# A change to a kernel

A Trainium2 kernel in raw Bass. Each change is traced through the code before it is run; then its result is given, and at the end why.

## The inputs

From the reference program:

~~~python
D_MODEL = 1024
BATCH = 1
SEQ = 512
DEPTH = 2
HEAD_DIM = 64
D_MIX = D_MODEL
N_HEADS_FOX = D_MIX // (2 * HEAD_DIM)
N_HEADS_DIL = D_MIX // (2 * HEAD_DIM)
D_FOX = N_HEADS_FOX * HEAD_DIM
D_DIL = N_HEADS_DIL * HEAD_DIM
N_IN = 4 * D_FOX + N_HEADS_FOX + 4 * D_DIL
PLE_DIM = 256
ROPE_THETA = 500000.0
ROPE_DIM = HEAD_DIM // 4
DILATED_PATTERNS = ((128, 1), (512, 4), (2048, 16))
BLOCK = 128
EPS = 1e-6
NEG = -1e30
FORGET_BIAS_INIT = 3.0
CHUNK = 64
N_MEM = 256
D_MIX_2 = D_MODEL
D_A = D_MIX_2 // 2
D_B = D_MIX_2 - D_A
HGRN_KDIM = 128
HGRN_HEADS = D_A // HGRN_KDIM
HGRN_VDIM = D_A // HGRN_HEADS
POOL_WINDOWS = (2, 4, 8, 16)
POOL_GROUPS = len(POOL_WINDOWS)
POOL_CH = D_B // POOL_GROUPS
D_IN = 4 * D_A + D_B
D_FF = ((8 * D_MODEL // 3) + 127) // 128 * 128
XA_HEADS = 4
XA_HEAD_DIM = D_MODEL // XA_HEADS
_drawn_inputs = setup_inputs
def setup_inputs(seed=0):
    out = dict(first_inputs(seed))
    for name, value in second_inputs(seed + 1).items():
        if name != "x":
            out[name + "_2"] = value
    return out
def setup_inputs(seed=0):
    import zlib
    import numpy as np
    out = dict(_drawn_inputs(seed))
    spreads = {}
    factors = {'b_f': 40.952,
     'qk_norm_g': 3.672,
     'ple_norm_g': 3.472,
     'xa_norm_2': 5.451,
     'mem_norm_2': 3.752}
    for name, (base, spread) in spreads.items():
        noise = np.random.default_rng([zlib.crc32(name.encode()), seed]).standard_normal(out[name].shape)
        drawn = base * np.exp(spread * noise) if base else spread * noise
        out[name] = __import__('jax').numpy.asarray(drawn.astype(out[name].dtype))
    for name, factor in factors.items():
        out[name] = (out[name] * factor).astype(out[name].dtype)
    return out
~~~

## The kernel

This version passes the check below. Parts that the changes do not touch are left out, as marked.

~~~python
from contextlib import ExitStack
import numpy as np
import concourse.bass as bass
from concourse import mybir
F32 = mybir.dt.float32
F32R = mybir.dt.float32r
I32 = mybir.dt.int32
U8 = mybir.dt.uint8
ALU = mybir.AluOpType
ACT = mybir.ActivationFunctionType
AX = mybir.AxisListType
P = 128
DEPTH = 2
SEQ = 512
NT = SEQ // P
D = 1024
KD = D // P
# ... lines 18 to 20 left out
HEAD = 64
# ... lines 22 to 34 left out
BLK = 2048
# ... lines 36 to 71 left out
    after = (s > t).astype(np.float32)
# ... lines 73 to 86 left out
        self.sem, self.base = sem, base
    def at(self, n):
        return self.sem, self.base + n
# ... lines 90 to 130 left out
class Weights:
    def __init__(self, sig, raw, hi, lo, dram):
        self.raw, self.hi, self.lo, self.dram = raw, hi, lo, dram
        self.loaded = [sig(f"w_loaded{i}", 0) for i in range(2)]
        self.hi_done, self.lo_done, self.used = sig("w_hi_done", 0), sig("w_lo_done", 0), sig("w_used", 0)
        self.next, self.hi_next, self.lo_next = 0, 0, 0
# ... lines 137 to 142 left out
    def sums(self, pool, g, free):
        raw = self.raw[g % 2]
        a12, a11, a22, a21 = (raw[:, j * 512:(j + 1) * 512] for j in range(4))
        s3, s2, s4 = (self.S[:, j * 512:(j + 1) * 512] for j in range(3))
        pool.wait_ge(*self.loaded[g % 2].at(16 * (g // 2 + g % 2)))
        pool.wait_ge(*free)
# ... lines 149 to 154 left out
        pool.tensor_tensor(s4, s2, a12, ALU.add).then_inc(self.summed.sem, 1)
    def hi_first(self, act, g):
# ... lines 157 to 159 left out
        act.wait_ge(*self.used.at(g - 1))
        act.activation(self.hi[g % 2][:, 0:1536], self.raw[g % 2][:, 0:1536], ACT.Copy).then_inc(self.hi_first_done.sem, 1)
    def hi_rest(self, act, g):
        act.wait_ge(*self.summed.at(self.paired[g] + 1))
        act.activation(self.hi2[g % 2][:], self.S[:], ACT.Copy)
        act.activation(self.hi[g % 2][:, 1536:], self.raw[g % 2][:, 1536:], ACT.Copy).then_inc(self.hi_done.sem, 1)
# ... lines 166 to 177 left out
        at = ("a12", "a11", "a22", "s1", "s3", "s2", "s4").index(name)
# ... lines 179 to 183 left out
    def load_piece(self, sp, j):
        part = slice(j * 512, (j + 1) * 512)
        sp.dma_start(self.raw[0][:, part], self.dram[0][:, part]).then_inc(self.piece_loaded[j].sem, 16)
        self.next = 1
# ... lines 188 to 204 left out
    def load_upto(self, sp, end):
        for g in range(self.next, min(end, BLOCKS)):
            if g >= 2:
                sp.wait_ge(*self.lo_done.at(g - 1))
            sp.dma_start(self.raw[g % 2][:], self.dram[g]).then_inc(self.loaded[g % 2].sem, 16)
        self.next = max(self.next, min(end, BLOCKS))
    def split_hi(self, act, g):
# ... lines 212 to 216 left out
        if g >= 2:
            act.wait_ge(*self.used.at(g - 1))
        act.activation(self.hi[g % 2][:], self.raw[g % 2][:], ACT.Copy).then_inc(self.hi_done.sem, 1)
    def split_lo(self, dve, g):
        if g >= BLOCKS or g < self.lo_next:
            return
        assert g == self.lo_next, g
        self.lo_next += 1
        dve.wait_ge(*self.hi_done.at(g + 1))
        dve.tensor_tensor(self.lo[g % 2][:], self.raw[g % 2][:], self.hi[g % 2][:], ALU.subtract).then_inc(self.lo_done.sem, 1)
# ... lines 227 to 237 left out
    def wait_used(self, eng, g):
        eng.wait_ge(*self.used.at(g + 1))
# ... lines 240 to 246 left out
def tokens_block(pe, w, g, u, half, outs, nt=NT, ready=None, before=None):
# ... lines 248 to 256 left out
    last.then_inc(w.used.sem, 1)
def features_block(pe, w, g, u, outs, ready=None, chunk_done=None, hooks={}):
# ... lines 259 to 267 left out
    last.then_inc(w.used.sem, 1)
class Feed:
    def __init__(self, sig, k, u=None, gain=None, opening=False):
# ... lines 271 to 274 left out
    def split_hi(self, act, c):
        act.wait_ge(*self.x.at(c + 1))
        act.activation(self.u[0][:, c, :], self.k.XT[:, c, :], ACT.Copy, scale=self.gain(c)).then_inc(self.hi.sem, 1)
    def square(self, act, c):
# ... lines 279 to 281 left out
        to = self.square_of(c)
        act.activation(to[:], self.k.XT[:, c, :], ACT.Square).then_inc(self.squared.sem, 1)
# ... lines 284 to 287 left out
    def split_lo(self, dve, c):
        dve.wait_ge(*self.hi.at(c + 1))
        dve.scalar_tensor_tensor(self.u[1][:, c, :], self.k.XT[:, c, :], self.gain(c), self.u[0][:, c, :],
                                 ALU.mult, ALU.subtract).then_inc(self.lo.sem, 1)
# ... lines 292 to 300 left out
class RowNorm:
    def __init__(self, sig, k, feed, bank=7, along=True, row_bank=None, negative=False):
        self.k, self.feed, self.bank, self.negative = k, feed, bank, negative
# ... lines 304 to 336 left out
    def row(self, act):
        act.wait_ge(*self.turned.at(1))
        act.activation(self.k.R[:], self.k.PS[:, self.row_bank, :], ACT.Copy).then_inc(self.row_ready.sem, 1)
class Opening(Stage):
# ... lines 341 to 366 left out
    def scalar(self, act):
        k, m, feed = self.k, self.m, self.feed
        for c in range(KD):
# ... lines 370 to 374 left out
            act.activation(feed.u[0][:, c, :], k.XT[:, c, :], ACT.Copy, scale=feed.gain(c)).then_inc(feed.hi.sem, 1)
        for c in range(KD):
# ... lines 377 to 380 left out
            to = k.sq[c % 2] if c else k.total
            act.activation(to[:], k.XT[:, c, :], ACT.Square).then_inc(feed.squared.sem, 1)
        act.wait_ge(*self.small.at(16 * 6))
        act.activation(m.fa_both[:, :, 0:NH], m.fa_raw[:], ACT.Copy).then_inc(self.fa_hi.sem, 1)
    def vector(self, dve):
# ... lines 386 to 396 left out
        dve.tensor_tensor(m.fa_both[:, :, NH:2 * NH], m.fa_raw[:], m.fa_both[:, :, 0:NH], ALU.subtract).then_inc(self.fa_lo.sem, 1)
# ... lines 398 to 430 left out
class Residual(Stage):
    def __init__(self, sig, k, g0, u, feed, ready, aside=None, banks=(4, 5, 6, 7)):
        self.k, self.g0, self.u, self.feed, self.u_ready, self.aside, self.banks = k, g0, u, feed, ready, aside, banks
        self.first_done, self.turn, self.begun = sig("res_first", 3), None, 0
    def bank(self, c):
        return self.k.PS[:, self.banks[c] if c < 4 else c, :]
    def begin(self, pe, c):
# ... lines 438 to 445 left out
        if c == KD - 1:
            i.then_inc(self.k.w.used.sem, 1)
    def tile(self, pe, b, c):
# ... lines 449 to 457 left out
        if c == order[-1]:
            i.then_inc(w.used.sem, 1)
# ... lines 460 to 471 left out
    def vector(self, dve):
        k, feed = self.k, self.feed
        for b in range(4):
# ... lines 475 to 477 left out
            for c in (2 * b, 2 * b + 1):
# ... lines 479 to 482 left out
                dve.tensor_tensor(k.XT[:, c, :], self.bank(c), k.XT[:, c, :], ALU.add).then_inc(feed.x.sem, 1)
# ... lines 484 to 495 left out
class TurnByTiles(Stage):
# ... lines 497 to 503 left out
    def hi_of(self, act, c):
        act.wait_ge(*self.turned.at(self.place(c)))
        act.activation(self.u[0][:, c, :], self.k.PS[:, self.BANKS[c], :], ACT.Copy).then_inc(self.hi.sem, 1)
    def lo_of(self, dve, c):
        dve.wait_ge(*self.hi.at(self.place(c)))
        dve.tensor_tensor(self.u[1][:, c, :], self.k.PS[:, self.BANKS[c], :], self.u[0][:, c, :], ALU.subtract).then_inc(self.lo.sem, 1)
# ... lines 510 to 537 left out
class HeadScores:
    def __init__(self, sig, k, m, mask):
        self.PS, self.m, self.mask = k.PS, m, mask
# ... lines 541 to 543 left out
        self.at = [k.PS[:, 1, 384:512], k.PS[:, 2, 0:256], k.PS[:, 1, 0:384], k.PS[:, 0, 0:512]]
    def products(self, pe, h):
# ... lines 546 to 582 left out
class PairScores:
    def __init__(self, sig, k, m, mask):
        self.PS, self.m, self.mask = k.PS, m, mask
# ... lines 586 to 588 left out
    def at(self, odd, t):
        bank, a = ((2, 384), (0, 0), (2, 0), (0, 0))[t]
        return self.PS[:, bank + odd, a:a + (t + 1) * P]
    def product(self, pe, pair, t):
        for odd in range(2):
            rows = slice(odd * HEAD, (odd + 1) * HEAD)
            i = pe.matmul(self.at(odd, t), self.m.QP[rows, pair, t * P:(t + 1) * P], self.m.KP[rows, pair, 0:(t + 1) * P],
                          start=True, stop=True, tile_position=(odd * HEAD, 0))
        return i
    def first_product(self, pe, pair):
        if pair:
            pe.wait_ge(*self.shifted.at(2 * pair))
        self.product(pe, pair, 3)
    def next_products(self, pe, pair):
        self.product(pe, pair, 2)
        self.product(pe, pair, 0).then_inc(self.scored.sem, 1)
    def last_products(self, pe, pair):
        pe.wait_ge(*self.tops.at(pair + 1))
        self.product(pe, pair, 1).then_inc(self.scored.sem, 1)
# ... lines 608 to 646 left out
        proj.gate_piece(pe, 1)
        proj.gate_piece(pe, 2)
    def take(self, act, proj):
        self.exps(act, 0)
        self.exps(act, 1)
        proj.silu(act, 2)
class HeadsProjection(Stage):
    def __init__(self, sig, k, m, g0, u, layer, dilated, scores, opening, rows=None, u_ready=None, mixed=None, rows_free=None):
        self.k, self.m, self.g0, self.u, self.layer, self.dilated = k, m, g0, u, layer, dilated
        self.scores, self.opening, self.rows, self.u_ready, self.mixed, self.rows_free = scores, opening, rows, u_ready, mixed, rows_free
        self.z_out, self.sq_done, self.mean_ready = sig("heads_z_out_ff_products", 2 * NT), sig("heads_sq_done_w_hi_first", 2), sig("heads_mean_ready_w_lo_first", 2)
# ... lines 658 to 664 stand in the diff
            self.fa_ln, self.lf_ready, self.cum_done = sig("heads_fa_ln", 1), sig("heads_lf_ready", 1), sig("heads_cum_done", 1)
            self.cum_copied, self.cum_moved = sig("heads_cum_copied", 2), sig("heads_cum_moved", 32)
        self.qk_ready = [(self.even_copied, 2), (self.odd_copied, 2)] + ([] if dilated else [(self.cum_moved, 32)])
        self.gains = (2, 3) if dilated else (0, 1)
        self.angles = Angles(sig, m, opening) if dilated and layer == 0 else None
    def sync(self, sp):
        m = self.m
        self.k.w.load_upto(sp, self.g0 + 6)
        if not self.dilated:
            sp.wait_ge(*self.rows_set.at(2))
            sp.wait_ge(*self.cum_copied.at(2))
# ... lines 676 to 678 left out
    def gpsimd(self, pool):
        m = self.m
        if not self.dilated:
            pool.wait_ge(*self.rows_free[0].at(self.rows_free[1]))
            pool.memset(m.QT[HEAD:HEAD + 2, :, :], 1.0).then_inc(self.rows_set.sem, 1)
            pool.memset(m.KT[HEAD:HEAD + 2, :, :], 1.0).then_inc(self.rows_set.sem, 1)
    def heads(self, j, odd):
        if self.dilated:
# ... lines 687 to 691 left out
    def scalar(self, act):
        k, m, w, g0 = self.k, self.m, self.k.w, self.g0
        def rows_of(bank, t):
            return k.PS[:, bank + t, :]
        def take(j):
            w.wait_used(act, g0 + 2 * j + 1)
            for t in range(NT):
                act.activation(m.zn[j][:, t * 512:(t + 1) * 512], rows_of(4 * j, t), ACT.Copy, scale=k.rt[:, t:t + 1])\
# ... lines 700 to 708 left out
        def even_heads(j):
            act.wait_ge(*self.turned.at(j + 1))
            dst, src = self.heads(j, 0)
            act.activation(dst, src, ACT.Copy, scale=self.SCALES[j]).then_inc(self.even_copied.sem, 1)
# ... lines 713 to 722 left out
        if not self.dilated:
            act.wait_ge(*self.fa_done.at(1))
            act.activation(m.fa_rows[:], k.PS[0:2 * NH, 7, :], ACT.Copy).then_inc(self.fa_row.sem, 1)
# ... lines 726 to 733 left out
        if not self.dilated:
            act.wait_ge(*self.cum_done.at(1))
            act.activation(m.cum, k.PS[0:NH, 0, :], ACT.Copy).then_inc(self.cum_copied.sem, 1)
            act.activation(m.ncum[:], k.PS[0:NH, 0, :], ACT.Copy, scale=-1.0).then_inc(self.cum_copied.sem, 1)
# ... lines 738 to 746 left out
        for t in range(NT):
            act.activation(m.V[:, t, :], rows_of(4, t), ACT.Copy, scale=k.rt[:, t:t + 1]).then_inc(self.v_out.sem, 1)
# ... lines 749 to 754 left out
    def silu(self, act, f):
        act.wait_ge(*self.g_scaled.at(f + 1))
        act.activation(self.m.G[:, f, :], self.m.G[:, f, :], ACT.Silu).then_inc(self.g_out.sem, 1)
    def scale(self, dve, f):
# ... lines 759 to 763 left out
        dve.tensor_tensor(self.m.G[:, f, :], k.PS[:, 4 + f, :], k.R[:], ALU.mult).then_inc(self.g_scaled.sem, 1)
    def vector(self, dve):
# ... lines 766 to 774 left out
        def norm(j):
# ... lines 776 to 797 left out
            dve.sem_inc(self.normed.sem, 1)
# ... lines 799 to 820 left out
        if not self.dilated:
            dve.wait_ge(*self.fa_ln.at(1))
            dve.scalar_tensor_tensor(m.lf[:], m.fa_y[:], 0.0, m.fa_e[:], ALU.min, ALU.subtract).then_inc(self.lf_ready.sem, 1)
# ... lines 824 to 842 left out
    def first_queries(self, pe, t):
# ... lines 844 to 846 left out
        if t == NT - 1:
            i.then_inc(self.k.w.used.sem, 1)
    def tensor(self, pe):
# ... lines 850 to 857 left out
        def project(part, half, bank, before=None):
            tokens_block(pe, w, g0 + 2 * part + half, u, half, lambda t: k.PS[:, bank + t, :],
                         ready=self.u_ready if part == 0 else None, before=before)
        if self.rows:
            if g0 == 0:
# ... lines 863 to 868 left out
                i.then_inc(w.used.sem, 1)
# ... lines 870 to 930 left out
    def gate_piece(self, pe, n):
# ... lines 932 to 937 left out
        if n == 3:
            i.then_inc(self.k.w.used.sem, 1)
class Attention(Stage):
# ... lines 941 to 947 left out
    def copy_act(self, act, h):
# ... lines 949 to 952 left out
        flat = self.k.PS[:, self.TURNED:self.TURNED + banks, :].rearrange("p a n -> p (a n)")
        act.activation(self.m.PT[h % self.BUFFERS][:, 0:512 * banks], flat, ACT.Copy).then_inc(self.pt_act.sem, 1)
    def copy_dve(self, dve, h):
# ... lines 956 to 959 left out
        flat = self.k.PS[:, self.TURNED + banks:self.TURNED + 3, :].rearrange("p a n -> p (a n)")
        n = 1280 - 512 * banks
        dve.tensor_copy(self.m.PT[h % self.BUFFERS][:, 512 * banks:1280], flat[:, 0:n]).then_inc(self.pt_dve.sem, 1)
# ... lines 963 to 967 left out
    def gpsimd(self, pool):
        for pair in range(PAIRS):
# ... lines 970 to 972 left out
            wide = self.m.wide[pair % 2][:].rearrange("p (t two d) -> p t two d", two=2, d=HEAD)
            pool.tensor_copy(wide, self.m.rinv[pair % 2][:].unsqueeze(3).to_broadcast([P, NT, 2, HEAD])).then_inc(self.widened.sem, 1)
# ... lines 975 to 980 left out
    def weigh(self, dve, pair):
        dve.wait_ge(*self.spread.at(pair + 1))
        dve.wait_ge(*self.proj.g_out.at(pair + 1))
# ... lines 984 to 1002 left out
    def hi_of(self, act, pair):
        act.wait_ge(*self.mixed.at(pair + 1))
        act.activation(self.dest[0][:, self.first + pair, :], self.m.o[pair % 2][:], ACT.Copy).then_inc(self.hi.sem, 1)
    def lo_of(self, dve, pair):
        dve.wait_ge(*self.hi.at(pair + 1))
        dve.tensor_tensor(self.dest[1][:, self.first + pair, :], self.m.o[pair % 2][:], self.dest[0][:, self.first + pair, :],
                          ALU.subtract).then_inc(self.lo.sem, 1)
    def turn(self, pe, h):
# ... lines 1011 to 1014 left out
        flat = self.k.PS[:, self.TURNED:self.TURNED + 3, :].rearrange("p a n -> p (a n)")
# ... lines 1016 to 1020 left out
class HeadsAttention(Attention):
    TURNED, SPREAD, BUFFERS, COPIED = 3, 6, 2, (1, 1)
# ... lines 1023 to 1081 left out
class PairAttention(Attention):
    TURNED, SPREAD, BUFFERS, COPIED = 4, 7, 3, (2, 1)
# ... lines 1084 to 1168 left out
class PerLayer(Stage):
# ... lines 1170 to 1172 left out
        self.pair_done, self.copied = sig("ple_pair", 3), sig("ple_copied", 4)
# ... lines 1174 to 1176 left out
    def split_hi(self, act):
        act.wait_ge(*self.arrived.at(16))
        act.activation(self.m.p_hi[:], self.m.p_raw[:], ACT.Copy).then_inc(self.hi.sem, 1)
    def split_lo(self, dve):
        dve.wait_ge(*self.hi.at(1))
        dve.tensor_tensor(self.m.p_lo[:], self.m.p_raw[:], self.m.p_hi[:], ALU.subtract).then_inc(self.lo.sem, 1)
    def sync(self, sp):
        self.k.w.load_upto(sp, self.g + 3)
    def scalar(self, act):
        m = self.m
        self.k.w.split_hi(act, self.g + 1)
        for pair in range(4):
# ... lines 1189 to 1193 left out
            act.activation(m.ple[:, 2 * pair:2 * pair + 2, :], self.k.PS[:, b:b + 2, :], ACT.Copy).then_inc(self.copied.sem, 1)
    def vector(self, dve):
        self.k.w.split_lo(dve, self.g + 1)
    def tensor(self, pe):
# ... lines 1198 to 1200 left out
        for pair in range(4):
            if pair >= 2:
                pe.wait_ge(*self.copied.at(pair - 1))
# ... lines 1204 to 1207 left out
            i.then_inc((self.pair_done if pair < 3 else w.used).sem, 1)
class Gate(Stage):
    def __init__(self, sig, k, m, g0, u, feed, u_ready, rows):
        self.k, self.m, self.g0, self.u, self.feed, self.u_ready, self.rows = k, m, g0, u, feed, u_ready, rows
        self.first_done, self.scaled, self.sig_done = sig("res_first", 4), sig("gate_scaled", KD), sig("gate_sig", KD)
    def sync(self, sp):
        self.k.w.load_upto(sp, self.g0 + 6)
    def scalar(self, act):
        k = self.k
        self.rows.root(act)
        for b in range(4):
# ... lines 1219 to 1221 left out
            for c in (2 * b, 2 * b + 1):
                act.wait_ge(*self.scaled.at(c + 1))
# ... lines 1224 to 1228 left out
    def vector(self, dve):
# ... lines 1230 to 1232 left out
        for b in range(4):
# ... lines 1234 to 1236 left out
            for c in (2 * b, 2 * b + 1):
# ... lines 1238 to 1242 left out
                dve.tensor_tensor(t[:], k.PS[:, 4 + c % 4, :], k.R[:], ALU.mult).then_inc(self.scaled.sem, 1)
# ... lines 1244 to 1253 left out
    def tensor(self, pe):
        self.rows.sums(pe)
        self.u_ready(pe, KD - 1)
        for b in range(4):
            if b == 1:
                pe.wait_ge(*self.rows.row_ready.at(1))
            if b >= 2:
                pe.wait_ge(*self.scaled.at(2 * (b - 2) + 2))
            features_block(pe, self.k.w, self.g0 + b, self.u, lambda f: self.k.PS[:, 4 + (2 * b + f) % 4, :],
                           chunk_done=self.first_done, hooks={(0, KD - 1): self.rows.turn} if b == 0 else {})
class FeedForward(Stage):
    def __init__(self, sig, k, m, g0, u, u_ready, rows, feed, incoming, T, aside=None):
        self.k, self.m, self.g0, self.u, self.u_ready, self.rows, self.feed, self.aside = k, m, g0, u, u_ready, rows, feed, aside
        self.incoming, self.T = incoming, T
        self.scaled, self.silu, self.weighed, self.gated, self.h_hi, self.h_lo = (
            sig(f"ff_{n}", NCHUNK) for n in ("scaled", "silu", "weighed", "gated", "h_hi", "h_lo"))
        self.last_first = sig("ff_last_first", 0 if feed.u else 1)
# ... lines 1271 to 1277 stand in the diff
            k.w.pair(sig, self.up(c))
            k.w.pair(sig, self.gate(c))
    def up(self, c):
        return self.g0 + 3 * c - (1 if c else 0)
    def gate(self, c):
        return self.up(c) + 1
    def down(self, c):
        return self.up(c + 1) + 2 if c + 1 < NCHUNK else self.end - 1
    def sync(self, sp):
        self.k.w.load_upto(sp, self.g0 + 6)
        if self.floors:
# ... lines 1289 to 1296 left out
    B11, B12, B21, B22 = ((slice(4 * kh, 4 * kh + 4), slice(256 * th, 256 * th + 256)) for kh in range(2) for th in range(2))
    def gained_part(self, at):
        return self.m.xg[:, at[0], at[1]]
    def gpsimd(self, pool):
        w, T = self.k.w, self.T
        pool.wait_ge(*self.gained.at(4))
        pool.tensor_tensor(T.wide[:, 0], self.gained_part(self.B11), self.gained_part(self.B12), ALU.subtract).then_inc(self.t_pool.sem, 1)
        pool.wait_ge(*self.gained.at(KD))
        pool.tensor_tensor(T.wide[:, 1], self.gained_part(self.B12), self.gained_part(self.B22), ALU.subtract).then_inc(self.t_pool.sem, 1)
        for c in range(PLAIN, NCHUNK):
            w.sums(pool, self.up(c), w.lo_done.at(self.gate(c - 1) + 1) if c > PLAIN else self.rows.summed.at(1))
            w.sums(pool, self.gate(c), w.lo_done.at(self.up(c) + 1))
    def scalar(self, act):
        k, m, w, feed, T = self.k, self.m, self.k.w, self.feed, self.T
        def gained(c):
            if c == 0:
                act.wait_ge(*self.incoming.x.at(KD))
                act.wait_ge(*w.used.at(self.g0))
            act.activation(m.xg[:, c, :], k.XT[:, c, :], ACT.Copy, scale=self.incoming.gain(c)).then_inc(self.gained.sem, 1)
        def t_high(i):
            act.wait_ge(*(self.t_pool.at(i + 1) if i < 2 else self.t_dve.at(i - 1)))
            act.activation(T.hi[:, i], T.wide[:, i], ACT.Copy).then_inc(self.t_hi.sem, 1)
        def silu(c):
            act.wait_ge(*self.scaled.at(c + 1))
            act.activation(m.a[:], m.a[:], ACT.Silu).then_inc(self.silu.sem, 1)
# ... lines 1322 to 1331 stand in the diff
        self.rows.row(act)
        for c in range(4):
            gained(c)
        silu(0)
        w.split_hi(act, self.gate(1))
        for c in range(4, KD):
            gained(c)
        t_high(0)
        t_high(1)
        w.split_hi(act, self.down(0))
        t_high(2)
        high(0)
        silu(1)
        t_high(3)
        w.hi_first(act, self.up(2))
        w.hi_rest(act, self.up(2))
# ... lines 1348 to 1361 stand in the diff
            else:
                w.split_hi(act, self.down(c))
            high(c)
            if self.floors and c == 4:
                self.floors.scalar(act, 1)
        w.split_hi(act, self.end)
        if feed.u:
            for c in range(4):
                feed.split_hi(act, c)
            feed.square(act, 0)
            feed.square(act, 1)
# ... lines 1373 to 1376 left out
            feed.split_hi(act, 7)
            w.split_hi(act, self.end + 1)
            for c in range(3, KD):
                feed.square(act, c)
        else:
            for c in range(KD):
                feed.square(act, c)
    def vector(self, dve):
        k, m, w, feed, T = self.k, self.m, self.k.w, self.feed, self.T
        R = k.R[:].unsqueeze(1).to_broadcast([P, 2, SEQ])
        bank = [k.PS[:, b, 0:256] for b in range(4)]
# ... lines 1388 to 1422 stand in the diff
        def gate_plain(c):
            w.wait_used(dve, self.gate(c))
            dve.wait_ge(*self.weighed.at(c + 1))
            dve.tensor_tensor(m.h[:], k.PS[:, 2:4, :], m.a[:], ALU.mult).then_inc(self.gated.sem, 1)
        def weigh(c):
            dve.wait_ge(*self.silu.at(c + 1))
            dve.tensor_tensor(m.a[:], m.a[:], R, ALU.mult).then_inc(self.weighed.sem, 1)
        def low(c):
            dve.wait_ge(*self.h_hi.at(c + 1))
            dve.tensor_tensor(m.h_lo[c % 2][:], m.h[:], m.h_hi[c % 2][:], ALU.subtract).then_inc(self.h_lo.sem, 1)
        def add(c, pair):
            if pair < 3:
                dve.wait_ge(*self.pair_done.at(3 * c + pair + 1))
            else:
                w.wait_used(dve, self.down(c))
# ... lines 1438 to 1447 left out
        w.split_lo(dve, self.up(1))
# ... lines 1449 to 1452 left out
        w.split_lo(dve, self.gate(1))
        t_wide()
# ... lines 1455 to 1457 left out
        w.split_lo(dve, self.down(0))
        low(0)
        t_low(1)
        weigh(1)
        t_low(2)
        gate_plain(1)
        w.lo_first(dve, self.up(2))
        add(0, 0)
        w.lo_rest(dve, self.up(2))
        add(0, 1)
        low(1)
        add(0, 2)
        t_low(3)
        for c in range(PLAIN, NCHUNK):
# ... lines 1472 to 1495 stand in the diff
                w.lo_rest(dve, self.up(c + 1))
            else:
                w.split_lo(dve, self.down(c))
                add(c - 1, 0)
            add(c - 1, 1)
            low(c)
            add(c - 1, 2)
        add(NCHUNK - 2, 3)
        w.split_lo(dve, self.end)
        last = NCHUNK - 1
        if feed.u:
# ... lines 1507 to 1519 left out
        else:
# ... lines 1521 to 1525 left out
            for c in (KD - 2, KD - 1):
                if c == KD - 2:
                    dve.wait_ge(*self.last_first.at(1))
                else:
                    w.wait_used(dve, self.down(last))
# ... lines 1531 to 1534 left out
    def tensor(self, pe):
        k, m, w, T = self.k, self.m, self.k.w, self.T
        def down(c):
            g = self.down(c)
            w.ready(pe, g)
            pe.wait_ge(*self.h_lo.at(c + 1))
            for pair in range(4):
                if c == NCHUNK - 1 and pair >= 2:
                    pe.wait_ge(*self.feed.x.at(2 * (pair - 1)))
                elif 4 * c + pair >= 2:
                    pe.wait_ge(*self.added.at(4 * c + pair - 1))
                for f in (2 * pair, 2 * pair + 1):
                    for j in range(2):
                        i = split_products(pe, k.PS[:, 4 + f % 4, :], w.part(g, j * D + f * P, P),
                                           [x[:, j, :] for x in (m.h_hi[c % 2], m.h_lo[c % 2])], j == 0, j == 1)
                    if not self.feed.u and c == NCHUNK - 1 and f == KD - 2:
                        i.then_inc(self.last_first.sem, 1)
                i.then_inc((self.pair_done if pair < 3 else w.used).sem, 1)
        def product(g, name, moving, bank, fresh):
            for j in range(4):
                i = split_products(pe, k.PS[:, bank, 0:256], w.operand(g, name, j), moving(j), fresh and j == 0, j == 3, not fresh)
            return i
        def raw(at):
            return lambda j: [x[:, at[0].start + j, at[1]] for x in self.u]
        def combined(i):
            return lambda j: [x[:, i, j, :] for x in (T.hi, T.lo)]
        def paired(n, g):
# ... lines 1562 to 1586 stand in the diff
        features_block(pe, w, self.up(1), self.u, lambda f: k.PS[:, f, :])
        pe.wait_ge(*self.gated.at(1))
        features_block(pe, w, self.gate(1), self.u, lambda f: k.PS[:, 2 + f, :])
        down(0)
        pe.wait_ge(*self.scaled.at(2))
        for c in range(PLAIN, NCHUNK):
            paired(2 * (c - PLAIN), self.up(c))
            paired(2 * (c - PLAIN) + 1, self.gate(c))
            down(c - 1)
        down(NCHUNK - 1)
class SecondTables:
# ... lines 1598 to 1607 left out
class Floors:
# ... lines 1609 to 1620 left out
    def pieces(self, dve):
# ... lines 1622 to 1629 left out
        dve.tensor_tensor(l0, l0, m.esum[:], ALU.subtract)
        yield
        dve.tensor_tensor(l1, l1, m.esum[:], ALU.subtract)
        dve.drain()
        dve.sem_inc(p.rmax.sem, 1)
# ... lines 1635 to 1639 left out
        dve.tensor_tensor(l0, l0, m.lnsum[:], ALU.subtract)
        yield
        dve.tensor_tensor(l1, l1, m.lnsum[:], ALU.subtract)
# ... lines 1643 to 1663 left out
class MixerProjection(Stage):
# ... lines 1665 to 1671 left out
        self.vread, self.uread, self.silu = sig("mixer_vread", 1), sig("mixer_uread", 1), sig("mixer_silu", 1)
        self.lf, self.pooled, self.pool_copied = sig("mixer_lf", 1), sig("mixer_pooled", 4), sig("mixer_pool_copied", 4)
        self.qread, self.hnorm, self.lf_hi = sig("mixer_qread", NT), sig("mixer_hnorm", 1), sig("heads_fa_row", 1)
    def sync(self, sp):
        m, ins, l = self.m, self.ins, self.layer
        self.k.w.load_upto(sp, self.g0 + 3)
        sp.wait_ge(*self.k.w.used.at(self.g0 - 2))
# ... lines 1679 to 1684 left out
    def scalar(self, act):
# ... lines 1686 to 1707 left out
        each(m.V, 4, ACT.Copy, k.rt).then_inc(self.vread.sem, 1)
# ... lines 1709 to 1717 left out
        act.activation(m.LFhi[:, :, 0:DA], m.LF[:], ACT.Copy).then_inc(self.lf_hi.sem, 1)
        w.wait_used(act, g0 + 5)
        each(m.U, 0, ACT.Copy, k.rt).then_inc(self.uread.sem, 1)
# ... lines 1721 to 1723 left out
        each(m.G, 4, ACT.Silu, k.rt).then_inc(self.silu.sem, 1)
        for g in range(4):
            act.wait_ge(*self.pooled.at(g + 1))
            act.activation(m.pT[:, g, :], k.PS[:, g, :], ACT.Copy).then_inc(self.pool_copied.sem, 1)
        w.split_hi(act, g0 + 10)
    def vector(self, dve):
# ... lines 1730 to 1754 left out
        dve.tensor_tensor(m.t2[:], m.t2[:], rows[1], ALU.subtract).then_inc(self.diff.sem, 1)
# ... lines 1756 to 1764 left out
        dve.wait_ge(*self.silu.at(1))
        dve.tensor_tensor(m.G[:], m.G[:], m.hnorm[:].unsqueeze(1).to_broadcast(full), ALU.mult).then_inc(self.hnorm.sem, 1)
        w.split_lo(dve, g0 + 10)
    def tensor(self, pe):
        k, m, w, g0 = self.k, self.m, self.k.w, self.g0
        def project(part, half, bank, ready=None, before=None):
            tokens_block(pe, w, g0 + 2 * part + half, self.u, half, lambda t: k.PS[:, bank + t, :], ready=ready, before=before)
        project(0, 0, 0, ready=self.u_ready)
        project(0, 1, 0, before=lambda pe, t: self.rows.sums(pe) if t == 1 else None)
        self.rows.turn(pe)
        project(1, 0, 4, before=lambda pe, t: pe.wait_ge(*self.rows.row_ready.at(1)) if t == 3 else None)
# ... lines 1776 to 1792 left out
        pe.wait_ge(*self.silu.at(1))
        for half in range(2):
            features_block(pe, w, g0 + 8 + half, self.u, lambda f: k.PS[:, 4 + 2 * half + f, :])
class PoolAndStates(Stage):
# ... lines 1797 to 1802 left out
    def scalar(self, act):
# ... lines 1804 to 1806 left out
        act.activation(uh[:, 6, 0:P], m.after, ACT.Copy).then_inc(self.tables_hi.sem, 1)
        for h in range(HH):
            act.activation(m.Q[:, h, :], k.PS[:, 4 + h, :], ACT.Copy).then_inc(self.proj.qread.sem, 1)
        act.activation(uh[:, 4:6, :].rearrange("p a n -> p (a n)"), m.level, ACT.Copy).then_inc(self.tables_hi.sem, 1)
# ... lines 1811 to 1813 left out
    def vector(self, dve):
# ... lines 1815 to 1817 left out
        dve.tensor_tensor(self.u[1][:, 0:NT, :], m.LF[:], m.LFhi[:, :, 0:DA], ALU.subtract).then_inc(self.lf_lo.sem, 1)
# ... lines 1819 to 1878 left out
class Recurrence(Stage):
# ... lines 1880 to 1903 left out
    def scalar(self, act):
        k, m = self.k, self.m
        def keys(h):
            act.wait_ge(*self.kturned.at(h + 1))
            act.activation(m.Kf[h % 2][:], k.PS[:, 4, :], ACT.Copy).then_inc(self.kcopied.sem, 1)
# ... lines 1909 to 1963 left out
    def vector(self, dve):
# ... lines 1965 to 1975 left out
        def keep(h):
# ... lines 1977 to 1979 left out
            for unit in range(self.UNITS):
# ... lines 1981 to 1993 left out
                dve.sem_inc(self.kept.sem, 1)
# ... lines 1995 to 2006 left out
        def finish(h):
# ... lines 2008 to 2013 left out
            dve.sem_inc(self.outread.sem, 1)
# ... lines 2015 to 2035 left out
    def tensor(self, pe):
# ... lines 2037 to 2047 left out
        def sums(h, c):
            if NT * h + c >= 2:
                pe.wait_ge(*self.exped.at(NT * h + c - 1))
            for half in range(2):
                bank = k.PS[:, 2 * (c % 2) + half, :]
# ... lines 2053 to 2124 left out
class CrossProjection(Stage):
# ... lines 2126 to 2136 left out
    def sync(self, sp):
        w = self.k.w
        w.load_upto(sp, self.g0 + 3)
        sp.wait_ge(*w.used.at(self.g0))
        sp.dma_start(self.m.mem_raw[:], self.mem_in).then_inc(self.mem_arrived.sem, 16)
        w.load_upto(sp, self.g0 + 14)
    def scalar(self, act):
        k, m, w, g0 = self.k, self.m, self.k.w, self.g0
        def take_q(b):
            w.wait_used(act, g0 + b)
            j = 2 * (b % 2)
            act.activation(m.q_hi[:, 2 * b:2 * b + 2, :], k.PS[:, j:j + 2, :], ACT.Copy, scale=XD ** -0.5).then_inc(self.q_copied.sem, 1)
        def key_hi(b):
            act.wait_ge(*self.k_copied.at(b + 1))
            act.activation(m.k_hi[:, 2 * b:2 * b + 2, :], m.kT[:, 2 * b:2 * b + 2, :], ACT.Copy).then_inc(self.k_hi.sem, 1)
# ... lines 2152 to 2160 left out
        for c in range(KD):
            act.activation(m.mem_hi[:, c, :], m.mem_raw[:, c, :], ACT.Copy, scale=self.gain(c)).then_inc(self.mem_hi.sem, 1)
# ... lines 2163 to 2388 left out
        self.done, self.stored = sig("final_done", KD), sig("final_stored", 16 * KD)
# ... lines 2390 to 2438 left out
    m.wide = [mem.put(f"wide{i}", [P, SEQ]) for i in range(2)]
    mem.top = big
    m.MT = [mem.put(f"mixT_{n}", [P, PAIRS, SEQ], F32R) for n in ("hi", "lo")]
    at = mem.top
# ... lines 2443 to 2458 left out
    m.S = [mem.put(f"S{i}", [P, 1280]) for i in range(2)]
# ... lines 2460 to 2471 left out
    m.sig = [mem.put(f"sig{i}", [P, SEQ]) for i in range(2)]
    assert mem.top <= big + 88 * 1024
    return m
def second_memory(mem, k, big, ua, rows_at):
# ... lines 2476 to 2478 left out
    m.level, m.after = m.table[:, 0:(LEVELS + 1) * P], m.table[:, (LEVELS + 1) * P:]
# ... lines 2480 to 2525 left out
    m.h_hi, m.h_lo = ([mem.put(f"ff_h_{n}{i}", [P, 2, SEQ], F32R) for i in range(2)] for n in ("hi", "lo"))
    assert mem.top <= big + 72 * 1024
    def combined(name, at):
        T = Box()
        mem.top = at
        T.hi = mem.put(f"{name}_hi", [P, 4, 4, 256], F32R)
        T.wide = mem.put(f"{name}_wide", [P, 4, 4, 256])
        mem.top = at + 16 * 1024
        T.lo = mem.put(f"{name}_lo", [P, 4, 4, 256], F32R)
        return T
# ... lines 2536 to 2560 left out
def two_models(nc, ins, out):
    mem, k = Memory(nc), Box()
    k.PS = nc.alloc_psum_tensor("PS", [P, 8, 512], F32)
# ... lines 2564 to 2574 left out
    raw, hi, lo = ([mem.put(f"w_{n}{i}", [P, BLK], t) for i in range(2)] for n, t in (("raw", F32), ("hi", F32R), ("lo", F32R)))
    big = mem.top
    mem.top = big + 88 * 1024
    k.R = mem.put("R", [P, SEQ])
# ... lines 2579 to 2582 left out
    free = mem.top
# ... lines 2584 to 2593 left out
    with ExitStack() as ctx:
        sig = Signals(nc, ctx)
        k.w = Weights(sig, raw, hi, lo, ins["weights"])
        k.w.hi2, k.w.lo2, k.w.S = k.w_hi2, k.w_lo2, k.w_S
# ... lines 2598 to 2602 left out
        for layer in range(DEPTH):
# ... lines 2604 to 2623 left out
            gate = Gate(sig, k, m1, g0 + 21, k.UB, feed, u_ready, rows)
# ... lines 2625 to 2654 left out
        stages.append(Closing(sig, k, RowNorm(sig, k, feed, bank=1), feed, out))
# ... lines 2656 to 2695 left out
def kernel(**inputs):
# ... lines 2697 to 2707 left out
    def ffn(n):
        up, gate, down = wide_blocks(a[n + "_w1_2"]), wide_blocks(a[n + "_w3_2"]), deep_blocks(a[n + "_w2_2"])
        order = [up[:, 0], gate[:, 0]]
        for c in range(1, NCHUNK):
            if c == PLAIN:
                up, gate = paired_blocks(a[n + "_w1_2"]), paired_blocks(a[n + "_w3_2"])
# ... lines 2714 to 2747 left out
~~~

## The check

Each version is built for the chip and then run in the instruction-level simulator with its race detector on. The run must end, and the outputs must be finite and agree with the reference within bounds. A version can fail by a data race, a semaphore race, a deadlock, NaN or inf, wrong values, a read of memory that it has not written, or a refusal by the build. The simulator fills memory that was never written with NaN and refuses most reads of bytes that still belong to an earlier tile.

## Change 1, to the kernel above

~~~diff
--- before.py
+++ after.py
@@ -658,7 +658,7 @@
         self.rstd_ready, self.normed, self.turned = sig("heads_rstd_ready_w_summed", 2), sig("heads_normed_ff_t_pool", 2), sig("heads_turned_ff_t_dve", 2)
         self.even_copied, self.odd_copied, self.v_out = sig("heads_even_copied_ff_t_hi", 2), sig("heads_odd_copied_ff_t_lo", 2), sig("heads_v_out_ff_reads", NT)
         self.g_done, self.g_scaled = sig("heads_g_done", 1), sig("heads_g_scaled_ff_gained", NT)
-        self.g_out, self.rows_set = sig("heads_g_out_ff_first_copied", NT), sig("heads_rows_set", 0 if dilated else 2)
+        self.g_out, self.rows_set = sig("heads_g_out_ff_copied", NT), sig("heads_rows_set", 0 if dilated else 2)
         if not dilated:
             self.fa_row, self.fa_turned = sig("heads_fa_row", 1), sig("heads_fa_turned", 1)
             self.fa_done, self.fa_z, self.fa_exp = sig("heads_fa_done", 1), sig("heads_fa_z", 1), sig("heads_fa_exp", 2)
@@ -1271,7 +1271,7 @@
         self.pair_done, self.added = sig("ff_pair", 3 * NCHUNK), sig("ff_added", 4 * (NCHUNK - 1))
         self.end, self.floors = g0 + 3 * NCHUNK, None
         n = 2 * (NCHUNK - PLAIN)
-        self.products, self.reads, self.first_copied = sig("heads_z_out_ff_products", 6 * n), sig("heads_v_out_ff_reads", 6 * n), sig("heads_g_out_ff_first_copied", n)
+        self.products, self.reads, self.copied = sig("heads_z_out_ff_products", 5 * n), sig("heads_v_out_ff_reads", 3 * n), sig("heads_g_out_ff_copied", 4 * n)
         self.gained, self.t_pool, self.t_dve = sig("heads_g_scaled_ff_gained", KD), sig("heads_normed_ff_t_pool", 2), sig("heads_turned_ff_t_dve", 2)
         self.t_hi, self.t_lo = sig("heads_even_copied_ff_t_hi", 4), sig("heads_odd_copied_ff_t_lo", 4)
         for c in range(PLAIN, NCHUNK):
@@ -1322,10 +1322,23 @@
         def high(c):
             act.wait_ge(*self.gated.at(c + 1))
             act.activation(m.h_hi[c % 2][:], m.h[:], ACT.Copy).then_inc(self.h_hi.sem, 1)
-        def first_copy(n, to, free):
+        bank = [k.PS[:, b, 0:256] for b in range(4)]
+        def copy_first(n):
+            act.wait_ge(*self.products.at(5 * n + 1))
+            if n:
+                act.wait_ge(*self.reads.at(3 * n))
+            else:
+                act.wait_ge(*self.scaled.at(2))
+            act.activation(bank[1], bank[0], ACT.Copy).then_inc(self.copied.sem, 1)
+        def copy_second(n):
+            act.wait_ge(*self.products.at(5 * n + 2))
+            act.activation(bank[2], bank[1], ACT.Copy).then_inc(self.copied.sem, 1)
+        def copy_third(n, to, free):
             act.wait_ge(*free)
-            act.wait_ge(*self.products.at(6 * n + 1))
-            act.activation(to[:, 1, 0:256], k.PS[:, 0, 0:256], ACT.Copy).then_inc(self.first_copied.sem, 1)
+            act.activation(to[:, 1, 0:256], bank[3], ACT.Copy).then_inc(self.copied.sem, 1)
+        def copy_fourth(n, to):
+            act.wait_ge(*self.products.at(5 * n + 4))
+            act.activation(to[:, 1, 256:512], bank[1], ACT.Copy).then_inc(self.copied.sem, 1)
         w.split_hi(act, self.g0 + 1)
         self.rows.root(act)
         w.split_hi(act, self.up(1))
@@ -1348,14 +1361,20 @@
         high(1)
         for c in range(PLAIN, NCHUNK):
             up, gate = 2 * (c - PLAIN), 2 * (c - PLAIN) + 1
+            copy_first(up)
             w.hi_first(act, self.gate(c))
-            first_copy(up, m.a, self.gated.at(c))
+            copy_second(up)
+            copy_third(up, m.a, self.gated.at(c))
             w.hi_rest(act, self.gate(c))
+            copy_fourth(up, m.a)
+            copy_first(gate)
+            silu(c)
             w.split_hi(act, self.down(c - 1))
-            first_copy(gate, m.h, self.h_lo.at(c))
-            silu(c)
+            copy_second(gate)
+            copy_third(gate, m.h, self.h_lo.at(c))
             if self.floors and c == 4:
                 self.floors.scalar(act, 0)
+            copy_fourth(gate, m.h)
             if c + 1 < NCHUNK:
                 w.hi_first(act, self.up(c + 1))
                 w.hi_rest(act, self.up(c + 1))
@@ -1388,35 +1407,33 @@
         def t_low(i):
             dve.wait_ge(*self.t_hi.at(i + 1))
             dve.tensor_tensor(T.lo[:, i], T.wide[:, i], T.hi[:, i], ALU.subtract).then_inc(self.t_lo.sem, 1)
-        def first_sums(n, to):
-            dve.wait_ge(*self.first_copied.at(n + 1))
-            dve.wait_ge(*self.products.at(6 * n + 2))
-            dve.tensor_tensor(to[:, 0, 256:512], bank[1], to[:, 1, 0:256], ALU.subtract).then_inc(self.reads.sem, 1)
+        def first_out(n, to, by):
+            dve.wait_ge(*self.products.at(5 * n + 3))
+            dve.tensor_tensor(to[:, 0, 0:256], bank[0], by[0], ALU.mult).then_inc(self.reads.sem, 1)
+        def lower_out(n, to, by):
+            dve.wait_ge(*self.copied.at(4 * n + 4))
+            dve.tensor_tensor(to[:, 1, 256:512], bank[3], to[:, 1, 256:512], ALU.subtract)
+            dve.wait_ge(*self.products.at(5 * n + 5))
+            dve.tensor_tensor(to[:, 1, 0:256], to[:, 1, 0:256], bank[2], ALU.subtract).then_inc(self.reads.sem, 1)
             dve.drain()
-            dve.wait_ge(*self.products.at(6 * n + 3))
-            dve.tensor_tensor(to[:, 1, 256:512], bank[2], to[:, 0, 256:512], ALU.add).then_inc(self.reads.sem, 1)
+            dve.tensor_tensor(to[:, 1, :], to[:, 1, :], by[2], ALU.mult)
+        def second_out(n, g, to, by):
+            w.wait_used(dve, g)
+            dve.tensor_tensor(to[:, 0, 256:512], bank[1], by[1], ALU.mult).then_inc(self.reads.sem, 1)
             dve.drain()
-            dve.wait_ge(*self.products.at(6 * n + 4))
-            dve.tensor_tensor(to[:, 1, 256:512], to[:, 1, 256:512], bank[3], ALU.subtract).then_inc(self.reads.sem, 1)
-        def first_quarter(n, to, by):
-            dve.wait_ge(*self.products.at(6 * n + 5))
-            dve.tensor_tensor(to[:, 0, 0:256], bank[0], by, ALU.mult).then_inc(self.reads.sem, 1)
+        def floors_piece(c):
+            if floor_pieces and c >= 3:
+                next(floor_pieces)
         floor_pieces = self.floors.pieces(dve) if self.floors else None
-        def last_sums(n, g, to):
-            dve.wait_ge(*self.products.at(6 * n + 6))
-            dve.tensor_tensor(to[:, 1, 0:256], bank[2], to[:, 0, 256:512], ALU.add).then_inc(self.reads.sem, 1)
-            if floor_pieces and n >= 2:
-                next(floor_pieces)
-            w.wait_used(dve, g)
+        by_R = k.R[:, 0:256], k.R[:, 256:512], k.R[:]
+        by_a = m.a[:, 0, 0:256], m.a[:, 0, 256:512], m.a[:, 1, :]
+        def t_wide():
+            dve.wait_ge(*self.t_pool.at(2))
+            dve.wait_ge(*self.gained.at(KD))
+            dve.tensor_tensor(T.wide[:, 2], T.wide[:, 1], self.gained_part(self.B11), ALU.subtract).then_inc(self.t_dve.sem, 1)
             dve.drain()
-            dve.tensor_tensor(to[:, 0, 256:512], bank[3], to[:, 0, 256:512], ALU.subtract).then_inc(self.reads.sem, 1)
-            dve.drain()
-        def t_wide():
-            dve.wait_ge(*self.t_pool.at(1))
-            dve.wait_ge(*self.gained.at(KD))
-            dve.tensor_tensor(T.wide[:, 2], self.gained_part(self.B22), T.wide[:, 0], ALU.add).then_inc(self.t_dve.sem, 1)
-            dve.drain()
-            dve.tensor_tensor(T.wide[:, 3], self.gained_part(self.B21), T.wide[:, 2], ALU.subtract).then_inc(self.t_dve.sem, 1)
+            dve.scalar_tensor_tensor(T.wide[:, 3], T.wide[:, 2], -1.0, self.gained_part(self.B21), ALU.mult, ALU.subtract)\
+               .then_inc(self.t_dve.sem, 1)
         def scale(c):
             w.wait_used(dve, self.up(c))
             dve.tensor_tensor(m.a[:], k.PS[:, 0:2, :], R, ALU.mult).then_inc(self.scaled.sem, 1)
@@ -1472,24 +1489,21 @@
             up, gate = 2 * (c - PLAIN), 2 * (c - PLAIN) + 1
             add(c - 2, 3)
             w.lo_first(dve, self.gate(c))
-            first_sums(up, m.a)
+            first_out(up, m.a, by_R)
             w.lo_rest(dve, self.gate(c))
-            first_quarter(up, m.a, k.R[:, 0:256])
-            last_sums(up, self.up(c), m.a)
-            dve.tensor_tensor(m.a[:, 0, 256:512], m.a[:, 0, 256:512], k.R[:, 256:512], ALU.mult)
-            dve.tensor_tensor(m.a[:, 1, :], m.a[:, 1, :], k.R[:], ALU.mult)
-            dve.drain()
+            lower_out(up, m.a, by_R)
+            second_out(up, self.up(c), m.a, by_R)
             dve.sem_inc(self.scaled.sem, 1)
-            w.split_lo(dve, self.down(c - 1))
             if self.aside and c == 8:
                 self.aside.take(dve)
-            first_sums(gate, m.h)
+            floors_piece(c)
             weigh(c)
-            dve.drain()
-            first_quarter(gate, m.h, m.a[:, 0, 0:256])
-            last_sums(gate, self.gate(c), m.h)
-            flat = [x[:].rearrange("p a n -> p (a n)")[:, 256:1024] for x in (m.h, m.a)]
-            dve.tensor_tensor(flat[0], flat[0], flat[1], ALU.mult).then_inc(self.gated.sem, 1)
+            w.split_lo(dve, self.down(c - 1))
+            floors_piece(c)
+            first_out(gate, m.h, by_a)
+            lower_out(gate, m.h, by_a)
+            second_out(gate, self.gate(c), m.h, by_a)
+            dve.sem_inc(self.gated.sem, 1)
             if c + 1 < NCHUNK:
                 w.lo_first(dve, self.up(c + 1))
                 add(c - 1, 0)
@@ -1562,25 +1576,21 @@
             done = self.products.sem
             pe.wait_ge(*w.lo_first_done.at(w.paired[g] + 1))
             if n:
-                pe.wait_ge(*self.reads.at(6 * n - 2))
+                pe.wait_ge(*self.reads.at(3 * n - 2))
             product(g, "a11", raw(self.B11), 0, True).then_inc(done, 1)
             w.ready(pe, g)
             if n == 0:
-                pe.wait_ge(*self.t_lo.at(3))
-            product(g, "s2", combined(2), 1, True).then_inc(done, 1)
-            pe.wait_ge(*(self.reads.at(6 * n - 1) if n else self.gated.at(2)))
-            product(g, "s3", combined(1), 2, True).then_inc(done, 1)
-            if n:
-                pe.wait_ge(*self.reads.at(6 * n))
-            product(g, "s1", combined(0), 3, True).then_inc(done, 1)
-            pe.wait_ge(*self.first_copied.at(n + 1))
+                pe.wait_ge(*self.t_lo.at(4))
+            pe.wait_ge(*(self.reads.at(3 * n - 1) if n else self.gated.at(2)))
+            product(g, "s3", combined(1), 3, True)
+            pe.wait_ge(*self.copied.at(4 * n + 1))
+            product(g, "s2", combined(2), 1, False).then_inc(done, 1)
             product(g, "a12", raw(self.B21), 0, False).then_inc(done, 1)
-            if n == 0:
-                pe.wait_ge(*self.t_lo.at(4))
-            pe.wait_ge(*self.reads.at(6 * n + 2))
+            pe.wait_ge(*self.copied.at(4 * n + 2))
+            product(g, "s1", combined(0), 1, False).then_inc(done, 1)
             product(g, "a22", combined(3), 2, False).then_inc(done, 1)
-            pe.wait_ge(*self.reads.at(6 * n + 3))
-            product(g, "s4", raw(self.B22), 3, False).then_inc(w.used.sem, 1)
+            pe.wait_ge(*self.copied.at(4 * n + 4))
+            product(g, "s4", raw(self.B22), 1, False).then_inc(w.used.sem, 1)
         features_block(pe, w, self.up(0), self.u, lambda f: k.PS[:, f, :], ready=self.u_ready)
         features_block(pe, w, self.gate(0), self.u, lambda f: k.PS[:, 2 + f, :], hooks={(0, 3): self.rows.sums, (1, 2): self.rows.turn})
         pe.wait_ge(*self.scaled.at(1))
~~~

### Trace

1. Hunks in order.
 - Hunk 1: renames the shared semaphore to `heads_g_out_ff_copied`.
 - Hunk 2: `products` 5n, `reads` 3n, `copied` 4n, with n = 2*(NCHUNK-PLAIN).
 - Hunk 3 (ScalarE): four copies. bank0 to bank1, bank1 to bank2, bank3 to `to[:,1,0:256]`, bank1 to `to[:,1,256:512]`.
 - Hunk 4: places those copies in the ScalarE loop; `silu(c)` moves ahead of `split_hi(down(c-1))`.
 - Hunk 5 (VectorE): `first_out`, `lower_out`, `second_out`, `floors_piece`; new `t_wide`.
 - Hunk 6: new VectorE loop order. `weigh(c)` is now followed by `split_lo`, and the `dve.drain()` after it is gone.
 - Hunk 7 (TensorE): new bank and wait order; s2, s1, a22 and s4 accumulate on banks 1 and 2.

2. Counts. Per n, the `done` increments are a11, s2, a12, s1, a22: five. `reads` increments come from first_out, lower_out's second operation and second_out: three. `copied` gets four. All match the declared totals. `product(g, "s3", ...)` carries no increment, but matmuls complete in program order, so 5n+2 covers bank 3. This closes.

3. Does the algebra hold? The passing formulas fix Q = s2*(B11-B12+B22) and P1 = a11*B11. They give C12 = s1*T0 + s4*B22 - Q + P1, C21 = s3*T1 + a22*T3 + Q - P1, and C22 = s3*T1 + Q - P1 - s1*T0. The new `T.wide[:, 2]` is wide1 - B11 = B12-B22-B11, the old value negated. The new wide3 is -wide2 - B21, also negated. So bank1 = P1 - Q after s2, bank2 = P1 - Q - a22*T3(old), and bank1 = P1 - Q + s1*T0 before s4. `bank[3] - to22` is C22, `to21 - bank[2]` is C21, bank1 after s4 is C12, and bank0 is a11*B11 + a12*B21. The four quarters are right.

4. Does accumulation on ScalarE-written banks add? The Trainium skill's PSUM page says ScalarE writes neither set nor clear the bits, and a matmul without `first_mm` adds where the bit is set. `features_block(pe, w, self.up(1), ...)` wrote banks 0 and 1 over 512 columns; `gate(1)` wrote banks 2 and 3. No starting product targets bank 1 or 2 inside `paired`, and down() uses banks 4 to 7. Columns 0:256 keep their bits for all n. The add happens.

5. Bank ownership at n = 0. a11 writes bank 0 after `scaled.at(1)` and `scaled.at(2)`. copy_first waits products 1 and `scaled.at(2)`, which covers scale(1)'s read of bank 1. s3 writes bank 3 after `gated.at(2)`. s2 waits copied 1. copy_second waits products 2, which transitively follows gated 2, so bank 2 is free. s1 and a22 wait copied 2. copy_third reads bank 3 while TensorE is on banks 0 to 2. copy_fourth waits products 4, and s4 waits copied 4.

6. Bank ownership at n = 1 and later. a11 waits reads 3n-2 (first_out, bank 0). s3 waits 3n-1, covering lower_out's reads of banks 3 and 2. copy_first waits 3n, second_out's read of bank 1. At the last n = 17 the numbers are 49, 50 and 51 of 54. DVE is FIFO, so the unincremented read of bank 3 completes before the incremented one. No collision.

7. Destination buffers. copy_third on m.a waits `self.gated.at(c)`, the last reader of m.a for c-1; on m.h it waits `self.h_lo.at(c)`. lower_out waits copied 4n+4, then drains before the multiply over row 1. second_out drains before `sem_inc`. These close.

8. t_wide. T.lo lies over T.wide, and wide2 now depends on wide1. `t_low(1)` rewrites wide1 only after `t_wide()` in VectorE order, and `t_pool.at(2)` guards the read. The drain separates wide2's write from its use. The address given to `combined` is left out, so overlap with xg is not judged.

9. Deadlock. ScalarE copy_first(gate) needs reads of second_out(up), which needs s4(up), which needs copy_fourth(up), issued earlier. split_hi(down(c-1)) needs up(c) used, met the same way. hi_first(up(c+1)) needs gate(c) used, after copy_fourth(gate). `floors_piece` is called twice per c from c = 3, the old total; at c = 4 ScalarE can reach floors.scalar(0) without first_out(gate). No cycle is visible.

10. Removed drain. Before: `weigh(c)`, `dve.drain()`, then `first_quarter(gate, m.h, m.a[:, 0, 0:256])`. Now: `weigh(c)` writes all of m.a with `.then_inc(self.weighed.sem, 1)`, then `w.split_lo(dve, self.down(c - 1))`, then `first_out(gate, m.h, by_a)` reads `m.a[:, 0, 0:256]`. Is the read ordered after the write? At c = 2 both floors_piece calls do nothing. split_lo waits `hi_done`, raised by ScalarE after silu(2), which precedes weigh rather than following it. first_out waits products 5*1+3 = 8. That a12 product depends on copied 5 (copy_first(gate), issued before silu(2)), reads 1 and 2, and the gate weights; none follows weighed 3. The only printed wait on `weighed` is in gate_plain, for c below PLAIN. The first drain after weigh(2) is inside lower_out, after first_out has read.

11. Could queue order serve? The skill's Vector engine page says the pipeline DRAIN does not make a same-engine read-after-write safe. It reports that one intervening VectorE operation removed the stale read on silicon, and split_lo is such an operation. So the chip might return right values. That is a measurement, not a synchronisation edge. The plain path has the same shape, `weigh(1)`, `t_low(2)`, `gate_plain(1)`, and still waits `self.weighed.at(c + 1)`. An ordering check built from semaphores and drains finds no edge here. The access recurs for every c from 2 to the last chunk.

12. Neighbouring reads. by_a[2] in lower_out follows that function's drain, and by_a[1] follows it too, so only first_out's read is exposed. Two floor pieces in one c now have no drain between them; their bodies are partly left out.

13. Weighing. Values, bits, banks, counts and progress close. The main open item is weigh(c)'s write of m.a against first_out(gate)'s read, with drain and wait both absent at c = 2, on every schedule. The forecast is a data race reported on m.a. The remaining doubt is whether the detector accepts same-queue order with an operation between.

Verdict before the run: it fails with a data race (chance of passing: 39 in 100).

### Result

The version failed with a data race.

~~~text
RaceCondition: Single-core race (core 0)
READ(ff_a_184) without proper synchronization with prior op WRITE(ff_a_184) which is DVE instruction #798, but this READ is only synchronized with DVE instructions through #797.
Prior Instruction I-5397 : DVE TensorTensor wait:S[ff_silu]>=3 out=[dt.float32@ff_a_184_set:[[1024, 128], [1, 1024]]] in=[dt.float32@ff_a_184_set:[[1024, 128], [1, 1024]], dt.float32@R_69_set:[[512, 128], [0, 2], [1, 512]]] op=AluOpType.mult  update:S[ff_weighed]++1
Current Instruction I-5401 : DVE TensorTensor wait:S[heads_z_out_ff_products]>=40 out=[dt.float32@ff_h_185_set:[[1024, 128], [1, 256]]] in=[dt.float32@PS_set:[[4096, 128], [1, 256]], dt.float32@ff_a_184_set:[[1024, 128], [1, 256]]] op=AluOpType.mult  update:S[heads_v_out_ff_reads]++1
~~~

## Trying a fix

Step 10 found this fault: VectorE write #798 is weigh(2), with `ff_silu` at 3, and the read waiting for 40 on `heads_z_out_ff_products` is first_out(gate). A drain directly after `weigh(c)` supplies the edge. It also separates the two `floors_piece(c)` calls, which lost the drain between them; a wait on `weighed` would not.

~~~diff
--- before.py
+++ after.py
@@ -1499,4 +1499,5 @@
             floors_piece(c)
             weigh(c)
+            dve.drain()
             w.split_lo(dve, self.down(c - 1))
             floors_piece(c)
~~~

The drain completes the write of all of `m.a` before `first_out` reads its first quarter, in every chunk from c = 2. It raises no semaphore, takes no space and waits for no other engine, so counts and deadlock reasoning stay as they were. The remaining risk is a fault the early stop hid: the left-out floor bodies, the unprinted address behind `T.wide`, or a semaphore order in the new bank handovers. These look closed where printed. Chance of passing: 80 in 100.

The patched version passed the check.

The run confirms that a drain after `weigh(c)` cures the fault for the check; the patched version was not run on a chip. It gives up queueing `split_lo` and the second `floors_piece(c)` without a drain. Just before `first_out(gate, m.h, by_a)` is another place for the drain as far as this race goes, but there it would not stand between the two floor pieces. "a wait on `weighed` would not" holds only for a wait after the second piece. The remark on the floor pieces rests on left-out bodies.

## Why change 1 failed

The rule comes from the message: a VectorE read must be synchronized with the VectorE write before it, and queue order alone does not count. Before the change a `dve.drain()` between `weigh(c)` and `first_quarter` protected the read. On the chip (not run) no harm follows: the Trainium skill's Vector engine page measured that one intervening VectorE operation removes the stale read, and `split_lo` is one.

On a chip. Only the checker objects to this; by the code and the pages no harm to the result on a chip follows (not run).

The trace in hindsight. Step 10 decided it: it named the pair, the first chunk concerned, the missing drain and the absent wait. Step 11 rightly held that a check built from semaphores and drains finds no edge here, and the message settles the doubt that step 13 kept.

The recounts in steps 2, 3 and 6 hold: 5, 3 and 4 increments per n; the negated `T.wide` terms; 49, 50 and 51 of 54 at n = 17.

The patched version keeps the algebra and the accumulation on ScalarE-written banks, so the pass bears them out for this check. Step 8 left the overlap with `xg` open on left-out lines, and the check found no fault there. Step 12 left the floor bodies open; the patched version puts a drain between the two pieces, so its pass does not show whether they needed one.

To carry over. When a VectorE sequence is reordered and a `dve.drain()` goes with the removed block, pair each write before the old drain with each later VectorE read of the same bytes, and look between the two for a drain, or for a wait whose count is reached only after the write has completed; an unrelated instruction between them, or its wait on something that does not follow the write, does not satisfy this checker.
